# A change to a kernel

A Trainium2 kernel in Tile. Each change is traced through the code before it is run; then its result is given, and at the end why.

## The inputs

From the reference program:

~~~python
D_MODEL = 2048
BATCH = 1
SEQ = 128
DEPTH = 1
DEC_BATCH = 1
DEC_SEQ = 128
PAST_LEN = 128
GRID_W = 64
HEAD_DIM = 128
A_HEADS = 8
A_KV_HEADS = 2
A_GROUP = A_HEADS // A_KV_HEADS
A_WINDOW = 128
BLOCK = 128
B_HEADS = 8
NA_ROWS_MAX = 8
NA_COLS = 16
D_FF = 4 * D_MODEL
ROPE_THETA = 10000.0
EPS = 1e-6
NEG = -1e30
Q_BLOCK = 128
A_Q = A_HEADS * HEAD_DIM
A_KV = A_KV_HEADS * HEAD_DIM
B_QKV = B_HEADS * HEAD_DIM
SPLIT_POINTS = (A_Q, A_Q + A_KV, A_Q + 2 * A_KV, A_Q + 2 * A_KV + B_QKV,
                A_Q + 2 * A_KV + 2 * B_QKV, A_Q + 2 * A_KV + 3 * B_QKV,
                A_Q + 2 * A_KV + 3 * B_QKV + D_MODEL)
IN_WIDTH = A_Q + 2 * A_KV + 3 * B_QKV + 2 * D_MODEL
SCALE = HEAD_DIM ** -0.5
kernel_name = "hybrid_dit_window_gqa_natten_prefix_step"
_drawn_inputs = setup_inputs
def setup_inputs(seed: int = 0) -> dict:
    key = jax.random.key(seed)
    ks = jax.random.split(key, 24)
    f32 = jnp.float32
    def nrm(k, shape, scale):
        return jax.random.normal(k, shape, f32) * scale
    return {
        "x_prompt": nrm(ks[0], (BATCH, SEQ, D_MODEL), 1.0),
        "x_sample": nrm(ks[1], (DEC_BATCH, DEC_SEQ, D_MODEL), 1.0),
        "cache_a_k": nrm(ks[2], (DEC_BATCH, DEPTH, PAST_LEN, A_KV_HEADS, HEAD_DIM), 1.0),
        "cache_a_v": nrm(ks[3], (DEC_BATCH, DEPTH, PAST_LEN, A_KV_HEADS, HEAD_DIM), 1.0),
        "cache_b_k": nrm(ks[4], (DEC_BATCH, DEPTH, PAST_LEN, B_HEADS, HEAD_DIM), 1.0),
        "cache_b_v": nrm(ks[5], (DEC_BATCH, DEPTH, PAST_LEN, B_HEADS, HEAD_DIM), 1.0),
        "c": nrm(ks[6], (DEC_BATCH, D_MODEL), 1.0),
        "c_ctx": nrm(ks[7], (D_MODEL,), 1.0),
        "norm1_w": 1.0 + nrm(ks[8], (DEPTH, D_MODEL), 0.01),
        "norm2_w": 1.0 + nrm(ks[9], (DEPTH, D_MODEL), 0.01),
        "w_ada": nrm(ks[10], (DEPTH, D_MODEL, 6 * D_MODEL), D_MODEL ** -0.5),
        "b_ada": nrm(ks[11], (DEPTH, 6 * D_MODEL), 0.01),
        "w_in": nrm(ks[12], (DEPTH, D_MODEL, IN_WIDTH), D_MODEL ** -0.5),
        "q_norm_a": 1.0 + nrm(ks[13], (DEPTH, HEAD_DIM), 0.01),
        "k_norm_a": 1.0 + nrm(ks[14], (DEPTH, HEAD_DIM), 0.01),
        "q_norm_b": 1.0 + nrm(ks[15], (DEPTH, HEAD_DIM), 0.01),
        "k_norm_b": 1.0 + nrm(ks[16], (DEPTH, HEAD_DIM), 0.01),
        "sink_a": nrm(ks[17], (DEPTH, A_HEADS), 0.5),
        "rpb_b": nrm(ks[18], (DEPTH, B_HEADS, 2 * NA_ROWS_MAX - 1, 2 * NA_COLS - 1), 0.1),
        "w_br_a": nrm(ks[19], (DEPTH, A_Q, D_MODEL), A_Q ** -0.5),
        "w_br_b": nrm(ks[20], (DEPTH, B_QKV, D_MODEL), B_QKV ** -0.5),
        "w_out": nrm(ks[21], (DEPTH, D_MODEL, D_MODEL), D_MODEL ** -0.5),
        "w_up": nrm(ks[22], (DEPTH, D_MODEL, D_FF), D_MODEL ** -0.5),
        "w_down": nrm(ks[23], (DEPTH, D_FF, D_MODEL), D_FF ** -0.5),
    }
def setup_inputs(seed=0):
    import zlib
    import numpy as np
    out = dict(_drawn_inputs(seed))
    spreads = {}
    factors = {'cache_a_k': 2.736,
     'norm1_w': 6.395,
     'norm2_w': 32.191,
     'b_ada': 3.235,
     'q_norm_a': 8.0,
     'k_norm_a': 5.731,
     'q_norm_b': 8.0,
     'k_norm_b': 5.521,
     'sink_a': 8.0,
     'rpb_b': 8.0,
     'cache_a_v': 8.0,
     'cache_b_k': 8.0,
     'cache_b_v': 8.0}
    for name, (base, spread) in spreads.items():
        noise = np.random.default_rng([zlib.crc32(name.encode()), seed]).standard_normal(out[name].shape)
        drawn = base * np.exp(spread * noise) if base else spread * noise
        out[name] = __import__('jax').numpy.asarray(drawn.astype(out[name].dtype))
    for name, factor in factors.items():
        out[name] = (out[name] * factor).astype(out[name].dtype)
    return out
~~~

## The kernel

This version passes the check below.

~~~python
from contextlib import ExitStack
import numpy as np
import concourse.bass as bass
import concourse.tile as tile
from concourse import mybir
from concourse._compat import with_exitstack
from concourse.masks import make_identity
F32 = mybir.dt.float32
F32R = mybir.dt.float32r
BF16 = mybir.dt.bfloat16
AF = mybir.ActivationFunctionType
OP = mybir.AluOpType
AX = mybir.AxisListType
P = 128
D = 2048
KC = D // P
HD = 128
NH = 8
GRID_W = 64
NA_COLS = 16
DFF = 8192
EPS = 1e-6
NEG = -1e30
SCALE = HD ** -0.5
GEN = 48
JOB_GAP = 5
JOB_AT = (0, 1, 3, 6, 8)
POST_AT = {("kvA", 0): -3, ("qA", 0): 0, ("qA", 1): 3, ("kB", 0): 6, ("qB", 0): 9, ("kB", 1): 13, ("qB", 1): 17}
LA = 4
T_AT = (4, 4)
PREP_IN = (4, 6)
LA_OUT = {3: 3, 4: 2, 5: 2, 6: 2, 7: 2, 8: 2}
RL = 4
G1_AT, G1_GAP = 12, 5
SS_AT, SS_GAP = 2, 3.2
PIECES = [[2 * i, 2 * i + 1] for i in range(8)]
G2_GAP = 6
CHUNKS = [2, 2, 2, 2, 4, 4]
ADA_AT = [None, 3, 12, 20, 26, 31, 40, 48]
XS_AT = {1: 6, 2: 16, 3: 34}
COL = {"qA": 0, "kvA": 1024, "qB": 1536, "kB": 2560, "vB": 3584, "gA": 4608, "gB": 6656}
@with_exitstack
def tile_hybrid_step(ctx: ExitStack, tc: tile.TileContext, a):
    nc = tc.nc
    ctx.enter_context(tc.manual_schedule())
    cp = ctx.enter_context(tc.tile_pool(name="consts", bufs=1))
    gp = ctx.enter_context(tc.tile_pool(name="gen", bufs=GEN))
    sp = ctx.enter_context(tc.tile_pool(name="small", bufs=6))
    pacc = ctx.enter_context(tc.tile_pool(name="pacc", bufs=4, space=bass.MemoryType.PSUM))
    paux = ctx.enter_context(tc.tile_pool(name="paux", bufs=4, space=bass.MemoryType.PSUM))
    act, dve, pe, pool, sync = nc.scalar, nc.vector, nc.tensor, nc.gpsimd, nc.sync
    def G(name, dt=F32):
        return gp.tile([P, 1024], dt, name=name, tag="g")
    def SM(n, name):
        return sp.tile([P, 32], F32, name=name, tag="s", bufs=14)[:, :n]
    def bank(name, pool_=None):
        return (pool_ or paux).tile([P, 512], F32, name=name, tag="b")
    def copy(out, in_):
        act.activation(out, in_, AF.Copy)
    def split(hi, lo, full):
        copy(hi, full)
        dve.tensor_tensor(lo, full, hi.bitcast(F32), op=OP.subtract)
    cols = cp.tile([P, 160], F32, name="cols")
    act.dma_start(cols, a["cols"])
    xnT = [G(f"xnT{g}").rearrange("p (k s t) -> p k s t", k=4, s=2) for g in range(4)]
    for g in range(4):
        sync.dma_start(xnT[g].rearrange("p k s t -> p (k s t)"), a["xT"][g])
    baT = cols[:, 32:128].rearrange("p (a k) -> p a k", k=KC)
    nwT = cols[:, 128:160].rearrange("p (a k) -> p a k", k=KC)
    wm = G("wm", BF16)[:, 0:512]
    dve.memset(wm, 0.0)
    def warm(n):
        ps = bank("ps_warm")
        for _ in range(n):
            pe.matmul(ps, wm[:, 0:P], wm, start=True, stop=True)
    onef = cp.tile([P, P], F32, name="onef")
    dve.memset(onef, 1.0)
    pw = cp.tile([P, 64], F32, name="pw")
    pool.memset(pw, -0.5)
    cpad = cp.tile([P, KC, 32], F32, name="cpad")
    pool.memset(cpad, 0.0)
    ident = cp.tile([P, P], F32, name="ident")
    make_identity(nc, ident)
    first = SM(1, "first")
    act.activation(first, pw[:, 0:1], AF.Sigmoid)
    def rsqrt(out, in_, add):
        n = in_.shape[-1]
        t = SM(n, "rs")
        pool.tensor_scalar(t, in_, add, None, op0=OP.add)
        pool.tensor_tensor(out, t, pw[:, :n], op=OP.pow)
    ones = cp.tile([P, P], F32R, name="ones")
    dve.tensor_copy(ones, onef)
    warm(10)
    ps_ss = bank("ps_ss")
    def square_x(g, eng):
        sq = G("sq")
        full = xnT[g].rearrange("p k s t -> p (k s t)")
        for e, c in eng:
            if e == "A":
                act.activation(sq[:, c], full[:, c], AF.Square)
            else:
                dve.tensor_tensor(sq[:, c], full[:, c], full[:, c], op=OP.mult)
        for i in range(8):
            pe.matmul(ps_ss[:, i % 2:i % 2 + 1], sq[:, P * i:P * i + P], onef[:, 0:1], start=g == 0 and i == 0,
                      stop=g == 3 and i == 7)
    lo_, hi_ = slice(0, 512), slice(512, 1024)
    square_x(0, [("A", lo_), ("D", hi_)])
    warm(2)
    sg = SM(32, "sg")
    act.activation(sg, cols[:, 0:32], AF.Sigmoid)
    dve.tensor_tensor(cpad[:, :, 0:2].rearrange("p k s -> p s k"),
                      cols[:, 0:32].rearrange("p (s k) -> p s k", s=2),
                      sg.rearrange("p (s k) -> p s k", s=2), op=OP.mult)
    for g in range(1, 4):
        square_x(g, [("A", lo_), ("D", hi_)])
    r = SM(2, "r")
    dve.tensor_scalar(r, ps_ss[:, 0:2], 1.0 / D, EPS, op0=OP.mult, op1=OP.add)
    pool.tensor_tensor(r, r, pw[:, 0:2], op=OP.pow)
    rD, rB = cp.tile([P, 2, P], F32, name="rD"), cp.tile([P, 256], F32, name="rB")
    ps_r = bank("ps_r")[:, 0:256]
    for s in range(2):
        dve.tensor_scalar(rD[:, s, :], ident, r[:, s:s + 1], None, op0=OP.mult)
    pe.matmul(ps_r, onef, rD.rearrange("p s t -> p (s t)"), start=True, stop=True)
    copy(rB, ps_r)
    def x_scale(g, k0=0, k1=4):
        v = xnT[g][:, k0:k1].rearrange("p k s t -> p k (s t)")
        dve.tensor_tensor(v, v, rB.unsqueeze(1).to_broadcast([P, k1 - k0, 256]), op=OP.mult)
    def wsrc(w, k0, c0):
        return w[k0 // 2, c0 // 512]
    wsteps = []
    cal = {}
    def at(i, fn):
        cal.setdefault(i, []).append(fn)
    pre = {}
    loads = []
    def load_at(i, fn):
        loads.append((i, len(loads), fn))
    def add_step(src, mm, key, half=0):
        st = {"half": half, "mm": mm, "key": key, "i": len(wsteps)}
        wsteps.append(st)
        def load():
            st["raw"] = G("raw")
            sync.dma_start(st["raw"], src)
        load_at(st["i"] - LA, load)
    def add_w(w, k0, c0, mm, key):
        for half in range(2):
            add_step(wsrc(w, k0 + 2 * half, c0), mm, key, half)
    def prep_hi(st):
        st["hi"] = G("wH", F32R)
        copy(st["hi"], st["raw"])
    def prep_lo(st, k):
        if k == 0:
            st["lo"] = G("wL", F32R)
        c = slice(512 * k, 512 * k + 512)
        dve.tensor_tensor(st["lo"][:, c], st["raw"][:, c], st["hi"].bitcast(F32)[:, c], op=OP.subtract)
    def prep(st):
        if "hi" not in st:
            prep_hi(st)
        if "lo" not in st:
            st["lo"] = G("wL", F32R)
            dve.tensor_tensor(st["lo"], st["raw"], st["hi"].bitcast(F32), op=OP.subtract)
        st.pop("raw")
        st["hl"] = tuple(st.pop(n).rearrange("p (k n) -> p k n", k=2) for n in ("hi", "lo"))
    prep_next = [0]
    def prep_to(end):
        while prep_next[0] < min(len(wsteps), end):
            prep(wsteps[prep_next[0]])
            prep_next[0] += 1
    la_at = {}
    def run():
        loads.sort(key=lambda x: x[:2])
        for st in wsteps:
            while loads and loads[0][0] <= st["i"] + RL:
                loads.pop(0)[2]()
            for j in sorted(j for j in pre if j <= st["i"]):
                for fn in pre.pop(j):
                    fn()
            prep_to(st["i"] + la_at.get(st["i"], LA) + 1)
            st["mm"](st)
            st["hl"] = None
            for fn in cal.pop(st["i"], []):
                fn()
    def mm3(acc, stat, st, first, last, order=(0, 1)):
        wh, wl = st["hl"]
        for k in range(2):
            kk = 2 * st["half"] + k
            for tb in order:
                sh, sl = stat(kk, tb)
                f, l = first and k == 0, last and k == 1
                pe.matmul(acc[tb], sh, wh[:, k, :], start=f, stop=False)
                pe.matmul(acc[tb], sh, wl[:, k, :], start=False, stop=False)
                pe.matmul(acc[tb], sl, wh[:, k, :], start=False, stop=l)
    def ada_load(box, part, c0, kq):
        for i in range(2):
            box[kq, i] = G("araw").rearrange("p (k n) -> p k n", k=2)
            sync.dma_start(box[kq, i].rearrange("p k n -> p (k n)"), a["w_gate"][part // 3, 2 * kq + i, c0 // 512])
    def pair_load(box, nsub, fb):
        for q in range(4):
            box[fb, q] = G("araw")
            sync.dma_start(box[fb, q], a["w_pair"][nsub, fb][:, 1024 * q:1024 * q + 1024])
    def pair_mm(box, j, fb):
        if j == 0:
            box["ps"] = bank("ps_ada")
        for q in range(4):
            raw = box.pop((fb, q)).rearrange("p (k n) -> p k n", k=4)
            for k in range(4):
                pe.matmul(box["ps"][32 * k:32 * k + 32, 256 * j:256 * j + 256], cpad[:, 4 * q + k, :], raw[:, k, :],
                          start=j == 0 and q == 0, stop=j == 1 and q == 3, tile_position=(0, 32 * k))
    def ada_evac(box, n=512):
        box["S"] = sp.tile([P, 512], F32, name="S", tag="S", bufs=2)
        copy(box["S"][:, 0:n], box.pop("ps")[:, 0:n])
    mod = {}
    def ada_cols(box, nsub, k0, nk):
        if nsub not in mod:
            mod[nsub] = (cp.tile([P, KC, 2], F32, name=f"shT{nsub}"), cp.tile([P, KC, 2], F32, name=f"scT{nsub}"))
        shT, scT = mod[nsub]
        ps = bank("ps_sel")
        for i in range(2 * nk):
            pe.transpose(ps[:, i * P:(i + 1) * P], box["S"][:, i * P:(i + 1) * P], ident)
        ks = slice(k0, k0 + nk)
        t = SM(4 * nk, "t")
        dve.tensor_reduce(t.rearrange("p (i m) -> p i m", m=2),
                          ps[:, 0:2 * nk * P].rearrange("p (i j m) -> p i m j", j=4, m=32)[:, :, 0:2, :],
                          axis=AX.X, op=OP.add)
        tv = t.rearrange("p (k w s) -> p w k s", w=2, s=2)
        for w, dst in ((1, scT), (0, shT)):
            b = baT[:, 3 * nsub + w, ks].unsqueeze(2).to_broadcast([P, nk, 2])
            dve.tensor_tensor(dst[:, ks, :], tv[:, w], b, op=OP.add)
        dve.scalar_tensor_tensor(scT[:, ks, :], scT[:, ks, :], 1.0,
                                 nwT[:, nsub, ks].unsqueeze(2).to_broadcast([P, nk, 2]), op0=OP.add, op1=OP.mult)
    hH, hL = [None] * 4, [None] * 4
    def make_h(k0, nk):
        shT, scT = mod[0]
        g = k0 // 4
        if k0 % 4 == 0:
            hH[g], hL[g] = (G(f"h{x}{g}", F32R).rearrange("p (k s t) -> p k s t", k=4, s=2) for x in "HL")
        for kk in range(k0, k0 + nk):
            for s in range(2):
                v = xnT[g][:, kk % 4, s, :]
                if s:
                    dve.tensor_scalar(v, v, scT[:, kk, s:s + 1], shT[:, kk, s:s + 1], op0=OP.mult, op1=OP.add)
                else:
                    act.activation(v, v, AF.Identity, scale=scT[:, kk, s:s + 1], bias=shT[:, kk, s:s + 1])
    def split_h(k0, nk):
        g, ks = k0 // 4, slice(k0 % 4, k0 % 4 + nk)
        split(hH[g][:, ks], hL[g][:, ks], xnT[g][:, ks])
    def h_stat(g):
        return lambda kk, tb: (hH[g][:, kk, tb, :], hL[g][:, kk, tb, :])
    w_in = a["w_in"]
    first_units = [("qA", 0), ("qA", 1), ("kvA", 0), ("qB", 0), ("qB", 1), ("kB", 0), ("kB", 1), ("vB", 0), ("vB", 1)]
    late_units = []
    nf = len(first_units)
    units = {}
    def start_steps(u, k0, nk):
        box = {}
        def mm(st, kt):
            if kt == 0:
                box["acc"] = [bank("acc", pacc) for _ in range(2)]
            acc = box["acc"]
            wh, wl = st["hl"]
            last = kt + 2 == nk
            for k in range(2):
                g, kg = divmod(k0 + kt + k, 4)
                for tb in range(2):
                    sh, sl = hH[g][:, kg, tb, :], hL[g][:, kg, tb, :]
                    pe.matmul(acc[tb], sh, wh[:, k, :], start=kt == 0 and k == 0, stop=False)
                    pe.matmul(acc[tb], sh, wl[:, k, :], start=False, stop=False)
                    pe.matmul(acc[tb], sl, wh[:, k, :], start=False, stop=last and k == 1)
            if not last:
                return
            if k0 == 0:
                units[u] = G(f"u_{u[0]}{u[1]}").rearrange("p (s n) -> p s n", s=2)
            for tb in range(2):
                if k0 == 0:
                    copy(units[u][:, tb, :], acc[tb])
                else:
                    dve.tensor_tensor(units[u][:, tb, :], units[u][:, tb, :], acc[tb], op=OP.add)
            box.clear()
        for kt in range(0, nk, 2):
            add_step(wsrc(w_in, k0 + kt, COL[u[0]] + 512 * u[1]), lambda st, kt=kt: mm(st, kt), u)
    def pre_at(i, fn):
        pre.setdefault(i, []).append(fn)
    def mod_pair(f):
        box, k0 = {}, 2 * f
        if f == 0:
            for j in range(2):
                pair_load(box, 0, j)
            for fn in [lambda: pair_mm(box, 0, 0), lambda: pair_mm(box, 1, 1), lambda: x_scale(0, 0, 2),
                       lambda: ada_evac(box), lambda: prep_hi(wsteps[0]), lambda: ada_cols(box, 0, 0, 2),
                       lambda: make_h(0, 2), lambda: prep_lo(wsteps[0], 0), lambda: split_h(0, 2),
                       lambda: prep_lo(wsteps[0], 1), lambda: x_scale(0, 2, 4)]:
                pre_at(0, fn)
            return
        i = ADA_AT[f]
        for j in range(2):
            load_at(i, lambda j=j: pair_load(box, 0, k0 + j))
            at(i, lambda j=j: pair_mm(box, j, k0 + j))
        at(i, lambda: ada_evac(box))
        at(i + 1, lambda: ada_cols(box, 0, k0, 2))
        at(i + 2, lambda: make_h(k0, 2))
        at(i + 3, lambda: split_h(k0, 2))
    for f in range(8):
        mod_pair(f)
    for g, i in XS_AT.items():
        at(i, lambda g=g: x_scale(g))
    k0 = 0
    for nk in CHUNKS:
        for u in first_units:
            start_steps(u, k0, nk)
        k0 += nk
    def unit(w, c0, ktiles, stat, evac, key, order="both"):
        box = {}
        n = len(ktiles)
        for j, k0 in enumerate(ktiles):
            def mm(st, j=j):
                if j == 0 and st["half"] == 0:
                    box["acc"] = [bank("acc", pacc) for _ in range(2)]
                mm3(box["acc"], stat(j), st, j == 0 and st["half"] == 0, j == n - 1 and st["half"] == 1)
                if j == n - 1 and st["half"] == 1:
                    evac(box["acc"])
            add_w(w, k0, c0, mm, key)
    def unit_raw(u):
        def evac(acc):
            units[u] = G(f"u_{u[0]}{u[1]}").rearrange("p (s n) -> p s n", s=2)
            for tb in range(2):
                copy(units[u][:, tb, :], acc[tb])
        return evac
    for u in late_units:
        unit(w_in, COL[u[0]] + 512 * u[1], [0, 4, 8, 12], h_stat, unit_raw(u), u)
    gates = {}
    sig_from = [10 ** 9]
    def unit_gate(u):
        def evac(acc):
            gates[u] = G(f"g_{u[0]}{u[1]}").rearrange("p (s n) -> p s n", s=2)
            for tb in range(2):
                act.activation(gates[u][:, tb, :], acc[tb], AF.Sigmoid if u in direct else AF.Copy)
        return evac
    direct = {("gA", 2), ("gA", 3)}
    for u in [("gB", n) for n in range(4)] + [("gA", n) for n in range(4)]:
        unit(w_in, COL[u[0]] + 512 * u[1], [0, 4, 8, 12], h_stat, unit_gate(u), u)
    def end_of(key):
        return max(st["i"] for st in wsteps if st["key"] == key)
    K2 = {}
    def load_consts():
        K2["rc"] = cp.tile([P, 2, 4, 32], F32, name="rope")
        sync.dma_start(K2["rc"].rearrange("p a b c -> p (a b c)"), a["rope"])
        wb = cp.tile([P, 4, HD], F32, name="wb")
        for n, name in enumerate(("q_norm_a", "k_norm_a", "q_norm_b", "k_norm_b")):
            sync.dma_start(wb[:, n, :], a[name][0].partition_broadcast(P))
        dve.tensor_scalar(wb, wb, float(HD) ** 0.5, None, op0=OP.mult)
        K2["wb"] = {"qA": wb[:, 0, :], "kvA": wb[:, 1, :], "qB": wb[:, 2, :], "kB": wb[:, 3, :]}
        sk = cp.tile([P, 2, NH], F32, name="sink")
        sync.dma_start(sk[:, 0, :], a["sink_a"][0].partition_broadcast(P))
        dve.tensor_scalar(sk[:, 1, :], sk[:, 0, :], -1.0, None, op0=OP.mult)
        K2["sink"], K2["nsink"] = sk[:, 0, :], sk[:, 1, :]
        ca = G("cacheA").rearrange("p (a h d) -> p a h d", a=4, h=2)
        sync.dma_start(ca[:, 0], a["cache_a_kT"])
        sync.dma_start(ca[:, 1], a["cache_a_v"][0, 0])
        kT, cbv = (G(n).rearrange("p (h d) -> p h d", h=NH) for n in ("kTcB", "cbv"))
        sync.dma_start(kT, a["cache_b_kT"])
        sync.dma_start(cbv, a["cache_b_v"][0, 0])
        K2["ca"], K2["kTcA"], K2["kTcB"], K2["cbv"] = ca, ca[:, 0], kT, cbv
    def load_bias():
        bias = G("bias").rearrange("p (h r c) -> p h r c", h=NH, r=2)
        sync.dma_start(bias.rearrange("p h r c -> p (h r c)"), a["rpb_qk"])
        for r in range(2):
            q = slice(r * GRID_W, (r + 1) * GRID_W)
            for r2 in range(2):
                n = GRID_W - NA_COLS
                v = bias[q, :, r2, 0:n]
                pool.affine_select(v, v, [[0, NH], [1, n]], OP.is_ge, NEG, base=NA_COLS // 2, channel_multiplier=-1)
                v = bias[q, :, r2, NA_COLS:]
                pool.affine_select(v, v, [[0, NH], [-1, n]], OP.is_ge, NEG, base=NA_COLS // 2 - 1 - NA_COLS,
                                   channel_multiplier=1)
        K2["bias"] = bias.rearrange("p h r c -> p h (r c)")
    s0 = len([st for st in wsteps if st["key"] in first_units])
    load_at(s0 - nf - 8, load_consts)
    load_at(s0 - nf - 6, load_bias)
    T = {}
    qk = {}
    def qk_stat(u, nh):
        raw = units[u]
        sq = G("sq").rearrange("p (s h d) -> p s h d", s=2, d=HD)[:, :, 0:nh, :]
        for s in range(2):
            act.activation(sq[:, s].rearrange("p h d -> p (h d)"), raw[:, s, 0:nh * HD], AF.Square)
        ssq, r = SM(2 * nh, "ssq"), SM(2 * nh, "rq")
        dve.tensor_reduce(ssq.rearrange("p (s h) -> p s h", s=2), sq, axis=AX.X, op=OP.add)
        rsqrt(r, ssq, HD * EPS)
        qk[u] = sq, r
    def qk_apply(u, nh):
        name, raw = u[0], units[u]
        x4 = raw.rearrange("p s (h d) -> p s h d", d=HD)[:, :, 0:nh, :]
        sq, r = qk.pop(u)
        w = K2["wb"][name]
        for s in range(2):
            for h in range(nh):
                dve.scalar_tensor_tensor(x4[:, s, h, :], x4[:, s, h, :], r[:, s * nh + h:s * nh + h + 1], w,
                                         op0=OP.mult, op1=OP.mult)
        if name in ("qA", "kvA"):
            rc = K2["rc"]
            y = x4[:, 1].rearrange("p h (b c) -> p h b c", c=32)
            t2 = sq[:, 0].rearrange("p h (b c) -> p h b c", c=32)
            for h in range(nh):
                dve.tensor_tensor(t2[:, h, 0::2, :], y[:, h, 1::2, :], rc[:, 1, 0::2, :], op=OP.mult)
                dve.tensor_tensor(t2[:, h, 1::2, :], y[:, h, 0::2, :], rc[:, 1, 1::2, :], op=OP.mult)
            cosb = rc[:, 0].rearrange("p b c -> p (b c)").unsqueeze(1).to_broadcast([P, nh, HD])
            dve.tensor_tensor(x4[:, 1], x4[:, 1], cosb, op=OP.mult)
            dve.tensor_tensor(x4[:, 1], x4[:, 1], sq[:, 0], op=OP.add)
        if name == "kvA":
            pool.dma_start(a["new_a_k"][0, 0].rearrange("t h d -> t (h d)"), raw[:, 0, 0:256])
            pool.dma_start(a["new_a_v"][0, 0].rearrange("t h d -> t (h d)"), raw[:, 0, 256:512])
        if name == "kB":
            pool.dma_start(a["new_b_k"][0, 0, :, 4 * u[1]:4 * u[1] + 4, :].rearrange("t h d -> t (h d)"), raw[:, 0, :])
    def qk_T(u, nh):
        x4 = units[u].rearrange("p s (h d) -> p s h d", d=HD)
        t = G(f"T_{u[0]}{u[1]}").rearrange("p (s h d) -> p s h d", s=2, d=HD)
        for s in range(2):
            ps = bank("ps_qT")
            for h in range(nh):
                pe.transpose(ps[:, h * P:(h + 1) * P], x4[:, s, h, :], ident)
            copy(t[:, s, 0:nh, :].rearrange("p h d -> p (h d)"), ps[:, 0:nh * P])
        T[u] = t
    def v_out(u):
        pool.dma_start(a["new_b_v"][0, 0, :, 4 * u[1]:4 * u[1] + 4, :].rearrange("t h d -> t (h d)"), units[u][:, 0, :])
    e0 = end_of(("vB", 1))
    post_at = {u: e0 + i for u, i in POST_AT.items()}
    for u, i in post_at.items():
        nh = 2 if u[0] == "kvA" else 4
        assert i >= end_of(u)
        at(i, lambda u=u, nh=nh: qk_stat(u, nh))
        at(i + 2, lambda u=u, nh=nh: qk_apply(u, nh))
        at(i + 5, lambda u=u, nh=nh: qk_T(u, nh))
    for n in range(2):
        at(end_of(("vB", n)), lambda n=n: v_out(("vB", n)))
    oH, oL = {}, {}
    def att_job(mix, s, g):
        st = {}
        nb = 1 + s
        nk = P * nb
        def kT(h, b):
            if mix == "A":
                return T["kvA", 0][:, s, g, :] if b == 0 else K2["kTcA"][:, g, :]
            return T["kB", g][:, s, h, :] if b == 0 else K2["kTcB"][:, 4 * g + h, :]
        def v(h, b):
            if mix == "A":
                return units["kvA", 0][:, s, 256 + g * P:256 + (g + 1) * P] if b == 0 else K2["ca"][:, 1, g, :]
            return units["vB", g][:, s, h * P:(h + 1) * P] if b == 0 else K2["cbv"][:, 4 * g + h, :]
        def scores():
            q = T["q" + mix, g]
            st["S"] = []
            for i in range(nb):
                st["S"].append(bank("ps_S"))
            hb = 4 // nb
            for h in range(4):
                for b in range(nb):
                    o = ((h % hb) * nb + b) * P
                    pe.matmul(st["S"][h // hb][:, o:o + P], q[:, s, h, :], kT(h, b), start=True, stop=True)
        def softmax():
            hb = 4 // nb
            prob = st["P"] = G("prob").rearrange("p (h k) -> p h k", h=4)
            mx, nm, den = SM(4, "mx"), SM(4, "nm"), SM(4, "den")
            sv = [x.rearrange("p (h k) -> p h k", h=hb) for x in st["S"]]
            if mix == "B" and s == 1:
                for i in range(nb):
                    hs = slice(i * hb, (i + 1) * hb)
                    dve.scalar_tensor_tensor(prob[:, hs, 0:P], sv[i][:, :, 0:P], SCALE,
                                             K2["bias"][:, 4 * g + i * hb:4 * g + (i + 1) * hb, :], op0=OP.mult, op1=OP.add)
                    act.activation(prob[:, hs, P:2 * P], sv[i][:, :, P:2 * P], AF.Copy, scale=SCALE)
                dve.tensor_reduce(mx, prob[:, :, 0:nk], axis=AX.X, op=OP.max)
                dve.tensor_scalar(nm, mx, -1.0, None, op0=OP.mult)
                for h in range(4):
                    act.activation(prob[:, h, 0:nk], prob[:, h, 0:nk], AF.Exp, bias=nm[:, h:h + 1], accum_out=den[:, h:h + 1])
            else:
                for i in range(nb):
                    dve.tensor_reduce(mx[:, i * hb:(i + 1) * hb], sv[i], axis=AX.X, op=OP.max)
                if mix == "A":
                    dve.scalar_tensor_tensor(nm, mx, -SCALE, K2["nsink"][:, 4 * g:4 * g + 4], op0=OP.mult, op1=OP.min)
                else:
                    dve.tensor_scalar(nm, mx, -SCALE, None, op0=OP.mult)
                for h in range(4):
                    act.activation(prob[:, h, 0:nk], sv[h // hb][:, h % hb, :], AF.Exp, bias=nm[:, h:h + 1], scale=SCALE,
                                   accum_out=den[:, h:h + 1])
            st["den"] = den
            if mix == "A":
                st["es"] = es = SM(4, "es")
                dve.tensor_tensor(es, nm, K2["sink"][:, 4 * g:4 * g + 4], op=OP.add)
                act.activation(es, es, AF.Exp)
        def normalise():
            den, prob = st["den"], st["P"]
            if mix == "A":
                dve.tensor_tensor(den, den, st["es"], op=OP.add)
            rd = SM(4, "rd")
            dve.reciprocal(rd, den)
            for h in range(4):
                dve.tensor_scalar(prob[:, h, 0:nk], prob[:, h, 0:nk], rd[:, h:h + 1], None, op0=OP.mult)
        def probs_T():
            st["PT"] = G("probT").rearrange("p (b h q) -> p b h q", b=2, h=4)
            for b in range(nb):
                ps = bank("ps_PT")
                for h in range(4):
                    pe.transpose(ps[:, h * P:(h + 1) * P], st["P"][:, h, b * P:(b + 1) * P], ident)
                copy(st["PT"][:, b].rearrange("p h q -> p (h q)"), ps)
        def values():
            ps = bank("ps_o")
            if mix == "A":
                for b in range(nb):
                    pe.matmul(ps, v(0, b), st["PT"][:, b].rearrange("p h q -> p (h q)"), start=b == 0, stop=b == nb - 1)
            else:
                for h in range(4):
                    for b in range(nb):
                        pe.matmul(ps[:, h * P:(h + 1) * P], v(h, b), st["PT"][:, b, h, :], start=b == 0, stop=b == nb - 1)
            if (mix, g) not in oH:
                oH[mix, g], oL[mix, g] = (G(f"o{x}{mix}{g}", F32R).rearrange("p (h s q) -> p h s q", h=4, s=2) for x in "HL")
            psv = ps.rearrange("p (h q) -> p h q", h=4)
            copy(oH[mix, g][:, :, s, :], psv)
            dve.tensor_tensor(oL[mix, g][:, :, s, :], psv, oH[mix, g][:, :, s, :].bitcast(F32), op=OP.subtract)
        return scores, softmax, normalise, probs_T, values
    t = 0
    for mix, s, g in [("A", 0, 0), ("A", 1, 0), ("A", 0, 1), ("A", 1, 1), ("B", 0, 0), ("B", 1, 0), ("B", 0, 1), ("B", 1, 1)]:
        need = [post_at["kvA", 0] + 6, post_at["qA", g] + 6] if mix == "A" else [
            post_at["kB", g] + 6, post_at["qB", g] + 6, end_of(("vB", g)) + 1]
        t = max([t + JOB_GAP] + need)
        for i, f in zip(JOB_AT, att_job(mix, s, g)):
            at(t + i, f)
    att_end = t + JOB_AT[-1]
    def sigmoids():
        for u in gates:
            if u not in direct:
                t = gates[u].rearrange("p s n -> p (s n)")
                act.activation(t, t, AF.Sigmoid)
    sig_at = end_of(("gA", 1)) + 2
    assert att_end < sig_at, (att_end, sig_at)
    at(sig_at, sigmoids)
    mH, mL = [None] * 4, [None] * 4
    mt = {}
    def tT(src, hi, lo):
        for s in range(2):
            ps = bank("ps_T")
            for k in range(4):
                pe.transpose(ps[:, k * P:(k + 1) * P], src[:, s, k * P:(k + 1) * P], ident)
            psv = ps.rearrange("p (k t) -> p k t", k=4)
            copy(hi[:, :, s, :], psv)
            dve.tensor_tensor(lo[:, :, s, :], psv, hi[:, :, s, :].bitcast(F32), op=OP.subtract)
    def HL(name):
        return [G(name + x, F32R).rearrange("p (k s t) -> p k s t", k=4, s=2) for x in "HL"]
    def br_unit(n):
        def evac_a(acc):
            for s in range(2):
                dve.tensor_tensor(gates["gA", n][:, s, :], gates["gA", n][:, s, :], acc[s], op=OP.mult)
        def evac_b(acc):
            gb = gates.pop(("gB", n))
            ga = gates.pop(("gA", n))
            for s in range(2):
                dve.tensor_tensor(gb[:, s, :], gb[:, s, :], acc[s], op=OP.mult)
                dve.tensor_tensor(ga[:, s, :], ga[:, s, :], gb[:, s, :], op=OP.add)
            mt[n] = ga
        def stat(mix):
            return lambda j: (lambda kk, tb: (oH[mix, j][:, kk, tb, :], oL[mix, j][:, kk, tb, :]))
        unit(a["w_br_a"], 512 * n, [0, 4], stat("A"), evac_a, ("ya", n))
        unit(a["w_br_b"], 512 * n, [0, 4], stat("B"), evac_b, ("yb", n))
        def trans():
            mH[n], mL[n] = HL(f"m{n}")
            tT(mt.pop(n), mH[n], mL[n])
        at(end_of(("yb", n)) + 2, trans)
    br0 = len(wsteps)
    for n in range(4):
        br_unit(n)
    x1 = {}
    gbc = {}
    xin = [a["x_prompt"][0], a["x_sample"][0]]
    def load_x(n):
        x1[n] = G(f"x1_{n}").rearrange("p (s n) -> p s n", s=2)
        for s in range(2):
            sync.dma_start(x1[n][:, s, :], xin[s][:, n * 512:(n + 1) * 512])
    ssq2 = cp.tile([P, 2, 4], F32, name="ssq2")
    def resid(which, acc, n, s):
        t = sp.tile([P, 512], F32, name="t", tag="S", bufs=2)
        dve.tensor_tensor(t, gbc[which, n][:, s, :], acc, op=OP.mult)
        dve.tensor_tensor(x1[n][:, s, :], x1[n][:, s, :], t, op=OP.add)
    def square_sum(n, s):
        t = sp.tile([P, 512], F32, name="t", tag="S", bufs=2)
        act.activation(t, x1[n][:, s, :], AF.Square, accum_out=ssq2[:, s, n:n + 1])
    def m_stat(j):
        return lambda kk, tb: (mH[j][:, kk, tb, :], mL[j][:, kk, tb, :])
    for n in range(4):
        at(br0 + 8 * n, lambda n=n: load_x(n))
    h2 = {}
    def out_unit(n):
        def evac(acc):
            for s in range(2):
                resid("g1", acc[s], n, s)
                square_sum(n, s)
        unit(a["w_out"], 512 * n, [0, 4, 8, 12], m_stat, evac, ("out", n))
    def split_unit(w, c0, stat, evac_s, key, mid):
        box = {"hl": []}
        tiles = [{} for _ in range(4)]
        def pass_s(s, at_k):
            for j in range(8):
                st = box["hl"][j]
                for k in range(2):
                    kk = 2 * (j % 2) + k
                    sh, sl = stat(j // 2)(kk, s)
                    pe.matmul(box["acc"][s], sh, st[0][:, k, :], start=j == 0 and k == 0, stop=False)
                    pe.matmul(box["acc"][s], sh, st[1][:, k, :], start=False, stop=False)
                    pe.matmul(box["acc"][s], sl, st[0][:, k, :], start=False, stop=j == 7 and k == 1)
                for fn in at_k.get(j, []):
                    fn()
            evac_s(box["acc"][s], s)
        for j in range(4):
            def mm(st, j=j):
                jj = 2 * j + st["half"]
                if jj == 0:
                    box["acc"] = [bank("acc", pacc) for _ in range(2)]
                box["hl"].append(st["hl"])
                stt = st["hl"]
                for k in range(2):
                    kk = 2 * st["half"] + k
                    sh, sl = stat(j)(kk, 0)
                    pe.matmul(box["acc"][0], sh, stt[0][:, k, :], start=jj == 0 and k == 0, stop=False)
                    pe.matmul(box["acc"][0], sh, stt[1][:, k, :], start=False, stop=False)
                    pe.matmul(box["acc"][0], sl, stt[0][:, k, :], start=False, stop=jj == 7 and k == 1)
                for fn in mid.get((0, jj), []):
                    fn()
                if jj == 7:
                    evac_s(box["acc"][0], 0)
                    pass_s(1, {i: mid.get((1, i), []) for i in range(8)})
                    box.clear()
            add_w(w, 4 * j, c0, mm, key)
    for n in range(3):
        out_unit(n)
    h2f, h2H, h2L = {}, {}, {}
    def norm2(s):
        sst, ms, r = SM(1, "ss"), SM(1, "ms"), SM(1, "r")
        dve.tensor_reduce(sst, ssq2[:, s, :], axis=AX.X, op=OP.add)
        dve.tensor_scalar(ms, sst, 1.0 / D, None, op0=OP.mult)
        rsqrt(r, ms, EPS)
        prep_to(end_of(("out", 3)) + 1 + PREP_IN[s])
        for n in range(4):
            if n not in h2f:
                h2f[n] = G(f"h2f{n}").rearrange("p (s n) -> p s n", s=2)
            if n % 2:
                act.activation(h2f[n][:, s, :], x1[n][:, s, :], AF.Copy, scale=r)
            else:
                dve.tensor_scalar(h2f[n][:, s, :], x1[n][:, s, :], r, None, op0=OP.mult)
    def norm2_T(s, g):
        shT, scT = mod[1]
        if g not in h2H:
            h2H[g], h2L[g] = HL(f"h2{g}")
        ps = bank("ps_h2")
        for k in range(4):
            pe.transpose(ps[:, k * P:(k + 1) * P], h2f[g][:, s, k * P:(k + 1) * P], ident)
        full = h2f[g][:, s, :].rearrange("p (k t) -> p k t", k=4)
        for k in range(4):
            kk = 4 * g + k
            if g % 2:
                dve.tensor_scalar(full[:, k, :], ps[:, k * P:(k + 1) * P], scT[:, kk, s:s + 1], shT[:, kk, s:s + 1],
                                  op0=OP.mult, op1=OP.add)
            else:
                act.activation(full[:, k, :], ps[:, k * P:(k + 1) * P], AF.Identity,
                               scale=scT[:, kk, s:s + 1], bias=shT[:, kk, s:s + 1])
    def norm2_split(s, g):
        split(h2H[g][:, :, s, :], h2L[g][:, :, s, :], h2f[g][:, s, :].rearrange("p (k t) -> p k t", k=4))
    def norm2_at(p, s):
        T, S = (lambda g: lambda: norm2_T(s, g)), (lambda g: lambda: norm2_split(s, g))
        j = T_AT[s]
        return {(p, j): [T(0), T(1), S(0)], (p, j + 1): [T(2), T(3), S(1)], (p, j + 2): [S(2), S(3)]}
    def evac_out3(acc, s):
        resid("g1", acc, 3, s)
        square_sum(3, s)
        norm2(s)
    split_unit(a["w_out"], 512 * 3, m_stat, evac_out3, ("out", 3), norm2_at(1, 0))
    aH, aL = {}, {}
    up_r = {}
    def h2_stat(j):
        return lambda kk, tb: (h2H[j][:, kk, tb, :], h2L[j][:, kk, tb, :])
    def up_evac(n, acc, s):
        if n not in up_r:
            up_r[n] = G(f"up{n}").rearrange("p (s n) -> p s n", s=2)
        act.activation(up_r[n][:, s, :], acc, AF.Relu)
        act.activation(up_r[n][:, s, :], up_r[n][:, s, :], AF.Square)
    def up_T(n):
        aH[n], aL[n] = HL(f"a{n}")
        tT(up_r.pop(n), aH[n], aL[n])
    def up_unit(n):
        w, c0 = a["w_up"], 512 * n
        if n == 0:
            split_unit(w, c0, h2_stat, lambda acc, s: up_evac(0, acc, s), ("up", 0), norm2_at(0, 1))
        else:
            unit(w, c0, [0, 4, 8, 12], h2_stat,
                 lambda acc: [up_evac(n, acc[s], s) for s in range(2)], ("up", n))
        at(end_of(("up", n)) + 2, lambda: up_T(n))
    def last_unit(w, c0, ktiles, stat, evac_s, key):
        box = {"hl": {}}
        n = 2 * len(ktiles)
        def mms(q, tb):
            wh, wl = box["hl"][q]
            for k in range(2):
                sh, sl = stat(q // 2)(2 * (q % 2) + k, tb)
                pe.matmul(box["acc"][tb], sh, wh[:, k, :], start=q == 0 and k == 0, stop=False)
                pe.matmul(box["acc"][tb], sh, wl[:, k, :], start=False, stop=False)
                pe.matmul(box["acc"][tb], sl, wh[:, k, :], start=False, stop=q == n - 1 and k == 1)
        for j, k0 in enumerate(ktiles):
            def mm(st, j=j):
                q = 2 * j + st["half"]
                if q == 0:
                    box["acc"] = [bank("acc", pacc) for _ in range(2)]
                box["hl"][q] = st["hl"]
                mms(q, 0)
                if q < n - 2:
                    mms(q, 1)
                if q == n - 1:
                    evac_s(box["acc"], 0)
                    mms(q - 1, 1)
                    mms(q, 1)
                    evac_s(box["acc"], 1)
                    box.clear()
            add_w(w, k0, c0, mm, key)
    dsum = {}
    last = len(PIECES) - 1
    def gate_sum(n):
        d = dsum.pop(n)
        for s in range(2):
            dve.tensor_tensor(d[:, s, :], d[:, s, :], gbc["g2", n][:, s, :], op=OP.mult)
            dve.tensor_tensor(x1[n][:, s, :], x1[n][:, s, :], d[:, s, :], op=OP.add)
    def out_s(acc, n, s):
        resid("g2", acc[s], n, s)
        out = a["y_prompt"] if s == 0 else a["y_sample"]
        sync.dma_start(out[0][:, n * 512:(n + 1) * 512], x1[n][:, s, :])
    def down_unit(p, n):
        def evac(acc):
            if p == 0:
                dsum[n] = G(f"dsum{n}").rearrange("p (s n) -> p s n", s=2)
            for s in range(2):
                if p == last:
                    out_s(acc, n, s)
                elif p == 0:
                    copy(dsum[n][:, s, :], acc[s])
                else:
                    dve.tensor_tensor(dsum[n][:, s, :], dsum[n][:, s, :], acc[s], op=OP.add)
        def stat(j):
            return lambda kk, tb: (aH[PIECES[p][j]][:, kk, tb, :], aL[PIECES[p][j]][:, kk, tb, :])
        if p == last and n == 3:
            last_unit(a["w_down"], 512 * n, [4 * j for j in PIECES[p]], stat, lambda acc, s: out_s(acc, n, s), ("down", p, n))
            return
        unit(a["w_down"], 512 * n, [4 * j for j in PIECES[p]], stat, evac, ("down", p, n))
        if p == last - 1:
            at(end_of(("down", p, n)) + 3, lambda: gate_sum(n))
    for n in PIECES[0]:
        up_unit(n)
    for p in range(len(PIECES)):
        nxt = PIECES[p + 1] if p + 1 < len(PIECES) else []
        for n in nxt[:1]:
            up_unit(n)
        for n in range(4):
            down_unit(p, n)
        for n in nxt[1:]:
            up_unit(n)
    def ex(i, fn):
        extra.setdefault(i, []).append(fn)
    extra = {}
    def spread(h, n):
        hi, lo = G("SH", F32R)[:, 0:512 * n], G("SL", F32R)[:, 0:512 * n]
        split(hi, lo, h)
        return hi, lo
    def gate_bc(which, n, box):
        gbc[which, n] = G(f"{which}_{n}").rearrange("p (s n) -> p s n", s=2)
        for s in range(2):
            ps = bank("ps_g")
            for i, t in enumerate(box["hl"]):
                pe.matmul(ps, ones, t[:, 512 * s:512 * s + 512], start=i == 0, stop=i == 1)
            copy(gbc[which, n][:, s, :], ps)
    def gate_init(box, part, n):
        box["acc"] = G("gacc").rearrange("p (s n) -> p s n", s=2)
        pool.memset(box["acc"], 0.0)
        for s in range(2):
            pool.dma_start(box["acc"][0:1, s, :], a["b_ada"][:, part * D + n * 512:part * D + (n + 1) * 512])
    def gate_dve(box, kq, half):
        raw = box.pop((kq, half))
        for j in range(2):
            for s in range(2):
                dve.scalar_tensor_tensor(box["acc"][:, s, :], raw[:, j, :], cpad[:, 4 * kq + 2 * half + j, s:s + 1],
                                         box["acc"][:, s, :], op0=OP.mult, op1=OP.add)
    def sched_gate(which, part, i0, gap):
        for n in range(4):
            box = {}
            ex(i0 + 4 * n * gap - 2, lambda box=box, n=n: gate_init(box, part, n))
            for kq in range(4):
                i = i0 + (4 * n + kq) * gap
                load_at(i, lambda box=box, n=n, kq=kq: ada_load(box, part, 512 * n, kq))
                ex(i, lambda box=box, kq=kq: gate_dve(box, kq, 0))
                ex(i + gap // 2, lambda box=box, kq=kq: gate_dve(box, kq, 1))
            ex(i + gap // 2, lambda box=box: box.update(hl=spread(box.pop("acc").rearrange("p s n -> p (s n)"), 2)))
            ex(i + gap // 2 + 4, lambda n=n, box=box: gate_bc(which, n, box))
        return i + gap // 2 + 4
    end = sched_gate("g1", 2, s0 + G1_AT, G1_GAP)
    assert end <= br0 + 32, (end, br0)
    for c in range(8):
        box = {}
        for j in range(2):
            i = s0 + SS_AT + int((4 * c + 2 * j) * SS_GAP)
            load_at(i, lambda box=box, c=c, j=j: pair_load(box, 1, 2 * c + j))
            ex(i, lambda box=box, c=c, j=j: pair_mm(box, j, 2 * c + j))
        ex(i, lambda box=box: ada_evac(box))
        ex(i + 1, lambda box=box, c=c: ada_cols(box, 1, 2 * c, 2))
    assert i + 1 <= end_of(("out", 2)), (i, end_of(("out", 2)))
    end = sched_gate("g2", 5, end_of(("up", 2)), G2_GAP)
    assert end <= end_of(("down", len(PIECES) - 2, 3))
    e = end_of(("out", 3))
    for i, v in LA_OUT.items():
        la_at[e + i] = v
    for i, fns in extra.items():
        cal[i] = fns + cal.get(i, [])
    run()
    assert not cal and not pre, (sorted(cal), sorted(pre))
_INS = ["x_prompt", "x_sample", "cache_a_k", "cache_a_v", "cache_b_k", "cache_b_v", "c", "c_ctx", "norm1_w", "norm2_w",
        "w_ada", "b_ada", "w_in", "q_norm_a", "k_norm_a", "q_norm_b", "k_norm_b", "sink_a", "rpb_b", "w_br_a", "w_br_b",
        "w_out", "w_up", "w_down"]
_OUTS = [("y_prompt", (1, 128, 2048)), ("y_sample", (1, 128, 2048)), ("new_a_k", (1, 1, 128, 2, 128)),
         ("new_a_v", (1, 1, 128, 2, 128)), ("new_b_k", (1, 1, 128, 8, 128)), ("new_b_v", (1, 1, 128, 8, 128))]
def _rope_table():
    n = HD // 4
    pos = np.arange(128)
    inv = np.float32(10000.0) ** (-np.arange(n, dtype=np.float32) / np.float32(n))
    out = np.zeros((128, 2, 4, n), np.float32)
    for i, p in enumerate((pos // GRID_W, pos % GRID_W)):
        ang = p.astype(np.float32)[:, None] * inv
        out[:, 0, 2 * i] = out[:, 0, 2 * i + 1] = np.cos(ang)
        out[:, 1, 2 * i], out[:, 1, 2 * i + 1] = -np.sin(ang), np.sin(ang)
    return out.reshape(128, 2 * HD)
def _layout(x):
    def tiles(w, n=512):
        k, m = w.shape
        return w.reshape(k // 256, 2, P, m // n, n).transpose(0, 3, 2, 1, 4).reshape(k // 256, m // n, P, 2 * n)
    out = {n: x[n] for n in ("x_prompt", "x_sample", "b_ada", "q_norm_a", "k_norm_a", "q_norm_b", "k_norm_b", "sink_a",
                             "cache_a_v", "cache_b_v")}
    for n in ("w_in", "w_br_a", "w_br_b", "w_out", "w_up", "w_down"):
        out[n] = tiles(x[n][0])
    out["xT"] = np.stack([x["x_prompt"][0], x["x_sample"][0]]).reshape(2, P, 4, 4, P).transpose(2, 4, 3, 0, 1).reshape(4, P, 1024)
    rows = np.concatenate([x["c_ctx"], x["c"][0], x["b_ada"][0], x["norm1_w"][0], x["norm2_w"][0]])
    out["cols"] = rows.reshape(160, P).T
    ada = x["w_ada"][0]
    out["w_gate"] = np.stack([tiles(ada[:, p * D:(p + 1) * D]) for p in (2, 5)])
    pairs = []
    for p in (0, 3):
        w = ada[:, p * D:(p + 2) * D].reshape(KC, P, 2, KC, P)
        pairs.append(w.transpose(3, 1, 0, 2, 4).reshape(KC, P, KC * 2 * P))
    out["w_pair"] = np.stack(pairs)
    out["cache_a_kT"] = x["cache_a_k"][0, 0].transpose(2, 1, 0)
    out["cache_b_kT"] = x["cache_b_k"][0, 0].transpose(2, 1, 0)
    q, k = np.arange(P)[:, None], np.arange(P)[None, :]
    rpb = x["rpb_b"][0]
    dr = k // GRID_W - q // GRID_W + rpb.shape[1] // 2
    dc = np.clip(k % GRID_W - q % GRID_W + rpb.shape[2] // 2, 0, rpb.shape[2] - 1)
    out["rpb_qk"] = rpb[:, dr, dc].transpose(1, 0, 2).reshape(P, NH * P)
    return {n: np.ascontiguousarray(v) for n, v in out.items()}
def kernel(**inputs):
    import concourse.bacc as bacc
    from concourse.bass_utils import run_bass_kernel_spmd
    nc = bacc.Bacc("TRN2", target_bir_lowering=False, num_devices=1)
    arrays, aps = {}, {}
    given = _layout({n: np.asarray(inputs[n]) for n in _INS})
    given["rope"] = _rope_table()
    for n, v in given.items():
        arrays[f"in_{n}"] = v
        aps[n] = nc.dram_tensor(f"in_{n}", v.shape, mybir.dt.from_np(v.dtype), kind="ExternalInput").ap()
    for n, shape in _OUTS:
        aps[n] = nc.dram_tensor(f"out_{n}", shape, F32, kind="ExternalOutput").ap()
    with tile.TileContext(nc) as tc:
        tile_hybrid_step(tc, aps)
    r = run_bass_kernel_spmd(nc, [arrays], core_ids=[0])
    return tuple(r.results[0][f"out_{n}"] for n, _ in _OUTS)
~~~

## The check

Each version is built for the chip and then run in the instruction-level simulator with its race detector on. The run must end, and the outputs must be finite and agree with the reference within bounds. A version can fail by a data race, a semaphore race, a deadlock, NaN or inf, wrong values, a read of memory that it has not written, or a refusal by the build. The simulator fills memory that was never written with NaN and refuses most reads of bytes that still belong to an earlier tile. Tile gives a tile its slot at its first write; tiles of one tag take their slots in the order in which the code first writes them, while other ready work may be reordered; a deadlock over slots is found when the kernel is built.

## Change 1, to the kernel above

~~~diff
--- before.py
+++ after.py
@@ -32,7 +32,8 @@
 LA_OUT = {3: 3, 4: 2, 5: 2, 6: 2, 7: 2, 8: 2}
 RL = 4
 G1_AT, G1_GAP = 12, 5
-SS_AT, SS_GAP = 2, 3.2
+SS_AT, SS_GAP = 2, 6.4
+FB_DVE, DOT_AT, DOT_GAP = 8, 72, 7
 PIECES = [[2 * i, 2 * i + 1] for i in range(8)]
 G2_GAP = 6
 CHUNKS = [2, 2, 2, 2, 4, 4]
@@ -211,8 +212,6 @@
         copy(box["S"][:, 0:n], box.pop("ps")[:, 0:n])
     mod = {}
     def ada_cols(box, nsub, k0, nk):
-        if nsub not in mod:
-            mod[nsub] = (cp.tile([P, KC, 2], F32, name=f"shT{nsub}"), cp.tile([P, KC, 2], F32, name=f"scT{nsub}"))
         shT, scT = mod[nsub]
         ps = bank("ps_sel")
         for i in range(2 * nk):
@@ -228,6 +227,8 @@
             dve.tensor_tensor(dst[:, ks, :], tv[:, w], b, op=OP.add)
         dve.scalar_tensor_tensor(scT[:, ks, :], scT[:, ks, :], 1.0,
                                  nwT[:, nsub, ks].unsqueeze(2).to_broadcast([P, nk, 2]), op0=OP.add, op1=OP.mult)
+    for n in range(2):
+        mod[n] = (cp.tile([P, KC, 2], F32, name=f"shT{n}"), cp.tile([P, KC, 2], F32, name=f"scT{n}"))
     hH, hL = [None] * 4, [None] * 4
     def make_h(k0, nk):
         shT, scT = mod[0]
@@ -794,7 +795,43 @@
         return i + gap // 2 + 4
     end = sched_gate("g1", 2, s0 + G1_AT, G1_GAP)
     assert end <= br0 + 32, (end, br0)
-    for c in range(8):
+    cB = {}
+    def load_cond():
+        for s in range(2):
+            for h in range(2):
+                cB[s, h] = G(f"cB{s}{h}")
+                sync.dma_start(cB[s, h], a["crow"][s:s + 1, 1024 * h:1024 * h + 1024].partition_broadcast(P))
+    def silu_cond(s, h):
+        t = G("sgB")
+        act.activation(t, cB[s, h], AF.Sigmoid)
+        dve.tensor_tensor(cB[s, h], cB[s, h], t, op=OP.mult)
+    def dot_load(box, fb, w):
+        for h in range(2):
+            box[w, h] = G("aT")
+            sync.dma_start(box[w, h], a["w_adaT"][w, fb - FB_DVE, h])
+    def dot(box, fb, w, s):
+        dst = mod[1][w][:, fb, s:s + 1]
+        for h in range(2):
+            raw = box[w, h]
+            out = raw if s else G("junk")
+            dve.tensor_tensor_reduce(out, raw, cB[s, h], 1.0, dst if h else baT[:, 3 + w, fb:fb + 1], OP.mult, OP.add, dst)
+    def dot_end():
+        scT = mod[1][1][:, FB_DVE:KC, :]
+        nw = nwT[:, 1, FB_DVE:KC].unsqueeze(2).to_broadcast([P, KC - FB_DVE, 2])
+        dve.scalar_tensor_tensor(scT, scT, 1.0, nw, op0=OP.add, op1=OP.mult)
+    load_at(DOT_AT - 8, load_cond)
+    for q in range(4):
+        ex(DOT_AT - 5 + q, lambda q=q: silu_cond(*divmod(q, 2)))
+    for n, fb in enumerate(range(FB_DVE, KC)):
+        box = {}
+        for w in range(2):
+            i = DOT_AT + (2 * n + w) * DOT_GAP
+            load_at(i, lambda box=box, fb=fb, w=w: dot_load(box, fb, w))
+            for s in range(2):
+                ex(i + s * DOT_GAP // 2, lambda box=box, fb=fb, w=w, s=s: dot(box, fb, w, s))
+    ex(i + DOT_GAP, dot_end)
+    assert i + DOT_GAP <= end_of(("out", 2)), (i, end_of(("out", 2)))
+    for c in range(FB_DVE // 2):
         box = {}
         for j in range(2):
             i = s0 + SS_AT + int((4 * c + 2 * j) * SS_GAP)
@@ -845,6 +882,9 @@
         w = ada[:, p * D:(p + 2) * D].reshape(KC, P, 2, KC, P)
         pairs.append(w.transpose(3, 1, 0, 2, 4).reshape(KC, P, KC * 2 * P))
     out["w_pair"] = np.stack(pairs)
+    f0 = FB_DVE * P
+    out["w_adaT"] = np.stack([ada[:, p * D + f0:(p + 1) * D].reshape(2, 1024, KC - FB_DVE, P).transpose(2, 0, 3, 1) for p in (3, 4)])
+    out["crow"] = np.stack([x["c_ctx"], x["c"][0]])
     out["cache_a_kT"] = x["cache_a_k"][0, 0].transpose(2, 1, 0)
     out["cache_b_kT"] = x["cache_b_k"][0, 0].transpose(2, 1, 0)
     q, k = np.arange(P)[:, None], np.arange(P)[None, :]
~~~

### Trace

1. The diff, hunk by hunk.
- Constants: `SS_GAP` 3.2 to 6.4; new `FB_DVE, DOT_AT, DOT_GAP = 8, 72, 7`.
- `ada_cols` no longer creates `mod[nsub]`; a loop creates `shT0/scT0/shT1/scT1`, each [P,16,2], in `cp`.
- New block: four `cB` tiles, `sgB`, `aT` and `junk`, all of tag "g" (48 slots). `tensor_tensor_reduce` on VectorE writes `mod[1][w][:, fb, s]` for fb 8..15, then `dot_end` runs. The pair loop shrinks to `c in range(4)`.
- Host: `w_adaT` [2,8,2,128,1024], `crow` [2,2048].

2. Step numbers. `CHUNKS` gives 1+1+1+1+2+2 = 8 steps per unit, times 9 units: `s0` = 72. The gates take 64 steps (72..135), so `br0` = 136. The branches take 32 steps (136..167), and `end_of(("out", 2))` = 191.
- Dot steps: i = 72 + 7(2n+w), so 72, 79, up to 177. `s * DOT_GAP // 2` is 0 or 3. `dot_end` sits at 184, and 184 <= 191 holds.
- Pair loop: i = 74 + int((4c+2j)·6.4) = 74, 86, 99, 112, 125, 138, 150, 163, and 164 <= 191 holds.
- Loads fire `RL` = 4 steps early: `load_cond` at step 60, `silu_cond` at 67..70, the first `dot_load` at 68, the first dot at 72. Every `box[w, h]` and `cB` name exists when it is used.

3. Is `w_adaT` laid out as the dot needs? The slice is [2048 d, 1024 f], reshaped to (h, d', fb, p) and transposed to (fb, h, p, d'). So `raw[p, d']` = ada[1024h+d', pD + 1024 + 128fb' + p]. `cB[s, h]` holds cond[1024h+d'] on every partition. `crow` row 0 is `c_ctx` and row 1 is `c`, the order of `cols[:, 0:32]`. The contraction index matches.

4. Does w select the same thing everywhere? `p in (3, 4)` gives w=0 part 3 and w=1 part 4. `mod[1][0]` is `shT` and `mod[1][1]` is `scT`. The bias is `baT[:, 3 + w, fb]`. `ada_cols` uses `baT[:, 3 * nsub + w, ks]` with `(1, scT), (0, shT)`, the same mapping. `dot_end` applies (sc+1)·`nwT[:, 1]` to columns 8..15 only, and `ada_cols` covers 0..7. Each column gets the factor once.

5. The seed chain. For h=0 the seed is the bias column and `dst` is written. For h=1 the seed is `dst`, and the result goes back to `dst`. Read that way, dst = bias + half 0 + half 1. For s=0 the product goes to `junk`, so `raw` survives. For s=1, three steps later, `out = raw` overwrites it in place after its last other reader. The signature of `tensor_tensor_reduce` is not printed, so the roles of `1.0`, the seed and the last argument cannot be confirmed. The Trainium skill, "VectorE: DVE Perf Modes", warns that a same-engine read of a fresh [P,1] value is stale without a semaphore. Here `dst` is a named operand of both instructions, which is what Tile's tracking orders. All inputs are fp32 SBUF operands starting at partition 0.

6. Who writes `mod[1]` before `norm2_T` reads it? Columns 0..7 come from `ada_cols` at steps 87, 113, 139 and 164. Columns 8..15 come from the dots, finished at 184. The first read falls inside step 199. All 16 columns by 2 are written.

7. PSUM. `ps_ada` now lives from j=0 to j=1 across 12 or 13 steps (74 to 86, 99 to 112) rather than about 6. It holds one of 4 `paux` slots during attention. With 8 pairs spaced 12.8 apart and about 6 held each, the old duty was one half. The new duty is also one half. At step 112 both `ps_ada` and score banks are live. Job times: t starts at max(5, 74, 77) = 77, since `e0` = 71 and `post_at["qA", 0]` = 71. It continues 82, 87, 92, 97, 102, 107, 112. For s=1 the two score banks are freed at t+1, while `ps_PT` and `ps_o` are freed inside their own call. At step 102 the count is `ps_ada` plus 2 score banks, and at 103 `probs_T` of the job from 97 is traced. `softmax` at 103 belongs to the later job and is appended after it, so that makes 1+2+1 = 4. At 82/83 the count is again 4: `probs_T` of job 77 at 83, plus `qk_T` of ("kB",0) at 82, which is traced before the scores. This fits exactly, with no fifth bank held against a later reader.

8. Tag "g": what grows? The four `cB` tiles are written at step 60 and last read at steps 177..180, so 4 slots are held throughout. Two `aT` tiles live from i−4 to i+3, overlapping the next pair briefly, so 2 to 4 slots. `junk` adds a transient slot. The removed pair loads lower the rate of 4-tile bursts but not their height. Net growth is about +6 to +8.

9. Count at step 82 of tiles whose last reader is traced later.
- `hH/hL`: 8, read until 135.
- Units: qA0 is freed at 76 and qA1 at 79, kB0 is still live. kvA, qB0, qB1, kB0, kB1, vB0 and vB1 make 7.
- `T` kvA, qA0, qA1: 3. `ca`, `kT`, `cbv`, `bias`: 4.
- `gates` gB0: 1. `prob` of job 77: 1. `sq` of qB0 (80..82): 1.
- Weights: hi/lo for steps 82..86 are 10. A weight load is keyed i−4 and fired at step +4, so raws run 8 ahead, and 4 are unprepped.
- g1 gate, starting at 84: `ada_load` fires at 80 for 2 tiles, and `gacc` at 82 is 1.
- `pair_load` for i=86 fires at 82: 4 tiles.
The subtotal is 8+7+3+4+3+14+3+4 = 46. New: `cB` 4, `aT` for i=79 2 (last read in the calendar of 82), `aT` for i=86 2 (loaded at 82). The total is 54, against 48.

10. Is the overshoot a cycle or only a stall? First writes of tag "g" follow code order, so each waits for any free slot. Prefetched tiles can wait only if the 48 held tiles can drain without the blocked write. At the top of step 82 the loads come first. Held before them are 46 − 4 (pair) − 1 (`gacc`) − 1 (new raw) − 2 (new hi/lo) = 38, plus 4 `cB` and 2 `aT`, which makes 44. The seven loads need 51. Releases can come from work that needs no new "g" tile: the matmuls of steps 82..85 free 8 hi/lo tiles, if TensorE may run them. Under `tc.manual_schedule()` the engine order is that of the code. `prep` of step 86 precedes `mm` of 82 in the trace but runs on ScalarE and VectorE. TensorE can run mm 82, which frees 2, and then meets calendar work that depends on ScalarE and VectorE, both stopped at `prep` behind the blocked loads. The s=1 dot that frees `aT` sits behind that `prep` on VectorE. So 51 + 2 − 2 = 51 remains above 48. How `manual_schedule` orders engines is not printed.

11. Weighing. Layout, bias, seeds and coverage close in steps 3 to 6, and PSUM just fits. The unprinted `tensor_tensor_reduce` signature leaves a possible refusal or wrong values. The slot count overshoots by about 3 even after the releases that can run, and a slot cycle is met at build, before any value is computed. The count carries an error of a few tiles. The forecast is a deadlock over tag "g" slots near step 82.

Verdict before the run: it deadlocks (chance of passing: 27 in 100).

### Result

The version deadlocked.

~~~text
DeadlockException: Deadlock detected!
Tile ps_S_2799 (needed by I-2804, InstMatmult from kernel.py::458) is waiting for a slot of tag 'b' of pool 'paux' (bufs=4); all of that tag's slots are held by ps_S_2798, ps_ada_2474, ps_qT_2778, ps_qT_2784.
Tile wH_2755 (needed by I-2756, InstActivation from kernel.py::60) is waiting for a slot of tag 'g' of pool 'gen' (bufs=48); all of that tag's slots are held by T_kvA0_2429, T_qA0_2542, T_qA1_2661, aT_2502, aT_2504, aT_2743, aT_2745, araw_2685, araw_2687, araw_2747, araw_2749, araw_2751, araw_2753, bias_1919, cB00_2085, cB01_2087, cB10_2089, cB11_2091, cacheA_1870, cbv_1874, g_gB0_2654, hH0_274, hH1_748, hH2_1209, hH3_1624, hL0_275, hL1_749, hL2_1210, hL3_1625, kTcB_1873, prob_2623, raw_2605, raw_2636, raw_2683, raw_2723, raw_2741, u_kB1_503, u_kvA0_362, u_qB0_385, u_qB1_443, u_vB0_529, u_vB1_ [cut]
If the tiles on a line above must be live at the same time, raise bufs= for their tag or give some of them another tag.
  line 908, in kernel: with tile.TileContext(nc) as tc:
~~~

## Why change 1 failed

Another version passed the same check. Against the failing version:

~~~diff
--- before.py
+++ after.py
@@ -33,7 +33,7 @@
 RL = 4
 G1_AT, G1_GAP = 12, 5
 SS_AT, SS_GAP = 2, 6.4
-FB_DVE, DOT_AT, DOT_GAP = 8, 72, 7
+FB_DVE, DOT_AT, DOT_GAP = 8, 100, 5
 PIECES = [[2 * i, 2 * i + 1] for i in range(8)]
 G2_GAP = 6
 CHUNKS = [2, 2, 2, 2, 4, 4]
~~~

Two slot waits close a cycle at step 82. The rule comes from the message: a first write waits for a free slot of its tag.

Before that step's loads, 44 "g" tiles are held, including four `cB` and two `aT`. One raw, two `aT` and four `araw` loads make 51. The step's matmuls free two hi/lo tiles and the `qk_T` transposes free the kB0 unit, which leaves 48. So `copy(st["hi"], st["raw"])` in `prep_hi` (`wH_2755`) finds no slot, and ScalarE stops.

TensorE could free slots with step 83's matmuls, but `scores` needs two banks first. `ps_ada` (live 74..86), two `ps_qT` and one `ps_S` fill `paux`. The `ps_qT` copies likely queue on ScalarE behind the blocked copy.

In the original kernel the eight `cB`/`aT` tiles are absent, so the same loads make 43 and the new hi/lo pair 45, within 48. With `SS_GAP` 3.2, `ps_ada` is also evacuated at 80.

`DOT_AT` = 100 moves `load_cond` to step 88 and the first `dot_load` to 96, which takes those eight tiles out of step 82. That cures this cycle. The five-bank demand remains in the passing version as a stall only.

The build yields no program.

On a chip. The build stops while the instructions are being ordered, so no program exists and nothing reaches a chip.

The trace in hindsight. Steps 9 and 10 decided it, but missed the PSUM leg.
- Step 7, "This fits exactly": step 82 asks for five banks (`ps_ada`, two `ps_qT`, two `ps_S`). Step 11's "PSUM just fits" rests on the same miscount.
- Step 9, "`sq` of qB0 (80..82)": its last read is at 80.
- Step 10 keeps three old raws; four are held (86..89). The two slips cancel, so 44 stands.
- Step 10, "51 + 2 − 2 = 51": the transposes also free the kB0 unit, giving 50, and TensorE stops for a bank. Its "behind the blocked loads" is also off: the message lists the seven loaded tiles among the holders, so the `prep` copy waits for its own `wH` slot.

Step 10 assumed the unprinted `manual_schedule` order, which the message fits. The passing version settles step 5's `tensor_tensor_reduce` doubt in the simulator.

To carry over. When a change adds long-lived tiles to a shared tag or stretches a PSUM tile's life, count the slots at the busiest step. Then follow each engine that could release a slot to its next allocation in every pool, since a wait for a bank can turn a stall into a cycle.
